# A change to a kernel

A Trainium2 kernel in raw Bass. Each change is traced through the code before it is run; then its result is given, and at the end why.

## The inputs

From the reference program:

~~~python
D_MODEL = 1024
BATCH = 1
SEQ = 256
DEPTH = 1
SSM_WIDTH = D_MODEL
SSM_GROUP = 16
SSM_GROUPS = SSM_WIDTH // SSM_GROUP
SSM_STATE = 64
SSM_CHUNK = 128
DT_MIN = 1e-3
DT_MAX = 1e-1
HEAD_DIM = 64
HEADS_PER_GROUP = D_MODEL // 128
DILATED_GROUPS = ((128, 1), (512, 4), (2048, 16))
N_DIL = len(DILATED_GROUPS)
ATTN_WIDTH = HEADS_PER_GROUP * HEAD_DIM
QKV_WIDTH = N_DIL * ATTN_WIDTH
ROPE_DIM = HEAD_DIM // 4
ROPE_THETA = 500000.0
Q_BLOCK = 128
NEG_INF = -1e30
EPS = 1e-6
SPLITS = (SSM_WIDTH, SSM_WIDTH, QKV_WIDTH, QKV_WIDTH, QKV_WIDTH, ATTN_WIDTH, D_MODEL, D_MODEL)
IN_WIDTH = sum(SPLITS)
HG_HEADS = 4
HG_DK = 128
HG_DV = 128
HG_WIDTH = HG_HEADS * HG_DK
HG_CHUNK = 64
DA_HEADS = 4
DA_HEAD = 64
DA_VDIM = 2 * DA_HEAD
DA_QK_WIDTH = DA_HEADS * 2 * DA_HEAD
DA_WIDTH = DA_HEADS * DA_VDIM
ROPE_THETA_2 = 10000.0
N_GROUPS = 4
EXPERTS_PER_GROUP = 8
N_EXPERTS = N_GROUPS * EXPERTS_PER_GROUP
TOP_K = 2
D_FF_EXPERT = 512
MOE_BLOCK = 128
def setup_inputs(seed=0):
    out = dict(first_inputs(seed))
    for name, value in second_inputs(seed + 1).items():
        if name != "x":
            out[name + "_2"] = value
    return out
def setup_inputs(seed=0):
    import zlib
    import numpy as np
    out = dict(_drawn_inputs(seed))
    spreads = {}
    factors = {'norm_w': 3.113,
     'lam_re': 200.0,
     'lam_im': 2.731,
     'b_re': 2.885,
     'b_im': 4.164,
     'c_im': 2.961,
     'q_norm_w': 3.795,
     'k_norm_w': 4.434,
     'hg_out_norm_2': 28.88,
     'da_k_norm_2': 15.481,
     'da_out_norm_2': 107.351,
     'b_router_group_2': 29.112,
     'b_router_expert_2': 31.856,
     'norm_mix_2': 2.956,
     'da_q_norm_2': 4.734,
     'norm_moe_2': 7.776}
    for name, (base, spread) in spreads.items():
        noise = np.random.default_rng([zlib.crc32(name.encode()), seed]).standard_normal(out[name].shape)
        drawn = base * np.exp(spread * noise) if base else spread * noise
        out[name] = __import__('jax').numpy.asarray(drawn.astype(out[name].dtype))
    for name, factor in factors.items():
        out[name] = (out[name] * factor).astype(out[name].dtype)
    return out
~~~

## The kernel

This version passes the check below. Parts that the changes do not touch are left out, as marked.

~~~python
import math
from contextlib import ExitStack
import numpy as np
import concourse.bass as bass
from concourse import mybir
F32 = mybir.dt.float32
I32 = mybir.dt.int32
ALU = mybir.AluOpType
ACT = mybir.ActivationFunctionType
AX = mybir.AxisListType
P = 128
T = 256
D = 1024
KD = D // P
# ... lines 15 to 65 left out
        self.sem, self.made = sem, 0
def mark(ins, sig):
    sig.made += 1
    ins.then_inc(sig.sem, 1)
    return sig.made
def link(eng, ins, sig):
    eng.wait_ge(sig.sem, mark(ins, sig))
class Banks:
    def __init__(self, tiles, full, free):
        self.tiles, self.full, self.free, self.n = tiles, full, free, len(tiles)
    def tile(self, s):
        return self.tiles[s % self.n]
    def to_fill(self, pe, s):
        if s >= self.n:
            pe.wait_ge(self.free[s % self.n], s // self.n)
    def filled(self, ins, s):
        ins.then_inc(self.full[s % self.n], 1)
    def to_read(self, eng, s):
        eng.wait_ge(self.full[s % self.n], s // self.n + 1)
    def emptied(self, ins, s):
        ins.then_inc(self.free[s % self.n], 1)
    def after_read(self, eng, s):
        eng.wait_ge(self.free[s % self.n], s // self.n + 1)
# ... lines 89 to 96 left out
UNIT = 4096
# ... lines 98 to 106 left out
def dense_of(h):
    return range(sum(HALVES[:h]), sum(HALVES[:h + 1]))
# ... lines 109 to 166 left out
def build(nc, A, out):
    stack = ExitStack()
    with stack:
        def sb(name, shape, dt=F32):
            return stack.enter_context(nc.sbuf_tensor(name, shape, dt))
        def sem(name):
            return stack.enter_context(nc.semaphore(name))
# ... lines 174 to 180 left out
        small = sb("small", [P, 1024])
        psum = stack.enter_context(nc.psum_tensor("psum", [P, 8, 512], F32))
        banks = [psum[:, i, :] for i in range(8)]
# ... lines 184 to 186 left out
        ident = C("ident")
# ... lines 188 to 196 left out
        def bc(ap, shape):
            return ap.to_broadcast(shape)
# ... lines 199 to 213 left out
        def project(pe, w, i, dst, lhs, c0=0):
# ... lines 215 to 218 left out
        def project_part(pe, w, i, dst, lhs, ks, c0=0):
# ... lines 220 to 247 left out
        def load_expert_unit(sp, m, group, half=0, ahead=False):
# ... lines 249 to 266 left out
        work = mem[:, 4 * UNIT:6 * UNIT]
        phase = work[:, 0:1024].rearrange("p (b n) -> p b n", b=2)
        sin_t = work[:, 1024:2048].rearrange("p (b n) -> p b n", b=2)
        cos_t = work[:, 2048:3072].rearrange("p (b n) -> p b n", b=2)
        tmp_a, tmp_b = work[:, 3584:4096], work[:, 4096:4608]
        rot_re, rot_im = work[:, 4608:5120], work[:, 5120:5632]
        scanned = work[:, 5632:7680].rearrange("p (b a n) -> p b a n", b=2, a=2)
        scan_re, scan_im = scanned[:, :, 0, :], scanned[:, :, 1, :]
        pool_tmp = work[:, 7680:8192]
        uT_, BTr_, BTi_, CTr_, CTi_, fa_, fb_, Hr_, Hi_, ptmp2, qT_, kT_, v_ = carve(
            0, [2048, 1024, 1024, 1024, 1024, 512, 512, 1024, 1024, 512, 3072, 3072, 3072])
        uT = uT_.rearrange("p (j t) -> p j t", j=8)
# ... lines 279 to 285 left out
        qT, kT = (b.rearrange("p (g h t) -> p g h t", g=3, h=4) for b in (qT_, kT_))
# ... lines 287 to 293 left out
        stag = [xres[:, :, :].rearrange("p i n -> p (i n)")[:, 0:1024], xres[:, :, :].rearrange("p i n -> p (i n)")[:, 1024:2048],
                xn[:, :, :].rearrange("p i n -> p (i n)")[:, 0:1024]]
        sq_tmp = xn[:, 1, :]
        normw, dskip = C("columns")[:, 0:8], C("columns")[:, 8:16]
        ss = small[:, 16:18]
        rstd = small[:, 18:20]
# ... lines 300 to 308 stand in the diff
        roprn = small[:, 550:566].rearrange("p (i n) -> p i n", i=2)
        ropsin = small[:, 566:582].rearrange("p (i n) -> p i n", i=2)
        ropcos = small[:, 582:598].rearrange("p (i n) -> p i n", i=2)
        hss = [small[:, 972 + 16 * n:988 + 16 * n] for n in range(3)]
        hrs = [small[:, 646 + 16 * n:662 + 16 * n] for n in range(3)]
        rows1 = v_[:, 2048:2304]
# ... lines 315 to 321 stand in the diff
        pj = Banks([banks[0], banks[1]], [sem("pj0_full"), sem("pj1_full")], [sem("pj0_free"), sem("pj1_free")])
# ... lines 323 to 329 stand in the diff
            return PJ_ATT + max(2 * m - 1, 0)
        for name, s in ([(f"u{n}", PJ_U + 4 * n + 3) for n in range(2)]
                        + [(name, PJ_QKV + dense_at(name) + 1) for name in DENSE]
                        + [(f"zs{n}", zs_fill(4 * n + 3)) for n in range(2)]
# ... lines 334 to 340 left out
        act1, dve1, pool1 = Signal(sem("act_step1")), Signal(sem("dve_step1")), Signal(sem("pool_step1"))
# ... lines 342 to 345 left out
        bu_full, bu_free = sem("bu_full"), Signal(sem("bu_free"))
        scan_done, state_ready, y_part = Signal(sem("scan_done")), Signal(sem("state_ready")), sem("y_part")
        y_free = Signal(sem("y_free"))
        sq_ready = sem("sq_ready")
        rope_in, rope_ready = sem("rope_in"), sem("rope_ready")
        hrs_ready, qk_ready, tables_ready = sem("hrs_ready"), Signal(sem("qk_ready")), sem("tables_ready")
# ... lines 352 to 363 left out
        diag2, rows2, square2 = work[:, 0:256], work[:, 256:512], work[:, 512:2560]
        hf_raw = work[:, 2560:3584].rearrange("p (h t) -> p h t", h=4)
        raw2 = area[:, 2048:4096].rearrange("p (k t) -> p k t", k=KD)
        raw2_ready, f_curved = sem("raw2_ready"), sem("f_curved")
        PAIRS = 16
        p_sb = [work[:, 1024 * n:1024 * n + 1024].rearrange("p (w n) -> p w n", w=2) for n in range(2)]
        pT = [work[:, 2048 + 1024 * n:3072 + 1024 * n].rearrange("p (w n) -> p w n", w=2) for n in range(2)]
        oT = work[:, 4608:5632].rearrange("p (j t) -> p j t", j=4)
        gate_a = work[:, 5632:6656].rearrange("p (j t) -> p j t", j=4)
# ... lines 373 to 378 left out
        zt = [work[:, 6656 + 256 * n:6912 + 256 * n] for n in range(2)]
# ... lines 380 to 392 left out
        def att_fills(a):
            return range(TP_ATT + 2 * a, TP_ATT + 2 * a + 2)
        def sync_of_first_layer(sp):
# ... lines 396 to 399 left out
            for n, dst in enumerate((BTr_, BTi_)):
                sp.dma_start(dst, A["ssm_b"][n]).then_inc(bt_in, 16)
            load_unit(sp, 1)
            for n in range(2):
                sp.dma_start(c_raw[n], A["ssm_c"][n]).then_inc(ct_in, 16)
            sp.dma_start(con[:, NCONST1:], A["constants"][:, NCONST1:]).then_inc(con2_in, 16)
            for n in range(2, 2 + len(DENSE) + 2):
# ... lines 407 to 413 stand in the diff
                sp.dma_start(dst, src, **kw).then_inc(par2_in, 16)
            for r in range(2):
                load(lb2[:, r], A["hg_lb_2"][r].rearrange("(k p) -> p k", p=P), allow_slow_non_contiguous=True)
            load(hgain, A["hg_out_norm_2"][0].partition_broadcast(P))
# ... lines 418 to 423 left out
        def gpsimd_of_first_layer(pool):
            pool.wait_ge(ct_in, 32)
            pool.wait_ge(prm_ready, 1)
            f_re, f_nim = (bc(prm[:, a, :].unsqueeze(2), [P, 32, 32]) for a in (FRE, NFIM))
            by_state = lambda ap: ap.rearrange("p (t n) -> p t n", t=32)
            cr, ci, t0, t1 = (by_state(a) for a in (*c_raw, *c_tmp))
            for dst, x0, x1, op in ((CTr_, f_re, f_nim, ALU.add), (CTi_, f_nim, f_re, ALU.subtract)):
                mark(pool.tensor_tensor(t0, cr, x0, ALU.mult), c_step)
                link(pool, pool.tensor_tensor(t1, ci, x1, ALU.mult), c_step)
                ins = pool.tensor_tensor(by_state(dst), t0, t1, op)
                link(pool, ins, c_step)
            pool.tensor_copy(prm[:, T1, 0:1], prm[:, FRE, 0:1]).then_inc(c_scaled, 1)
            for pr in range(PAIRS):
                b = pr % 2
                pool.wait_ge(scan_done.sem, pr + 1)
                if pr >= 4:
                    pool.wait_ge(y_part, pr // 2 - 1)
                hr, hi = Hr[pr % 4], Hi[pr % 4]
                link(pool, pool.tensor_tensor(hr, cos_t[:, b], scan_re[:, b], ALU.mult), pool1)
                link(pool, pool.tensor_tensor(pool_tmp, sin_t[:, b], scan_im[:, b], ALU.mult), pool1)
                link(pool, pool.tensor_tensor(hr, hr, pool_tmp, ALU.subtract), pool1)
# ... lines 445 to 450 stand in the diff
            act.dma_start(qk_col, A["qk_columns"]).then_inc(misc_in, 16)
            act.dma_start(posi[:, :], A["att_positions"]).then_inc(misc_in, 16)
            act.wait_ge(con_in, 16)
            act.activation(prm[:, DT, :], given[:, DT, :], ACT.Exp).then_inc(dt_ready, 1)
# ... lines 455 to 461 left out
            tp.to_read(act, TP_X)
            tp.emptied(act.activation(rows1, tp.tile(TP_X)[:, 0:256], ACT.Sqrt, scale=1.0 / D, bias=eps), TP_X)
# ... lines 464 to 466 left out
            def take_u(j):
                pj.to_read(act, PJ_U + j)
                pj.emptied(act.activation(uT[:, j, :], pj.tile(j)[:, 0:256], ACT.Copy), PJ_U + j)
            def trig(pr):
                b = pr % 2
                act.wait_ge(phase_ready.sem, pr + 1)
                if pr >= 2:
                    act.wait_ge(state_ready.sem, pr - 1)
                act.activation(decay[:, b, :, 1:256], bc(mag_c[:, 2 * pr:2 * pr + 2].unsqueeze(2), [P, 2, 255]), ACT.Copy)
                mark(act.activation(sin_t[:, b], phase[:, b], ACT.Abs, bias=quarter_off), act1)
                link(act, act.activation(cos_t[:, b], phase[:, b], ACT.Abs), act1)
                mark(act.activation(sin_t[:, b], sin_t[:, b], ACT.Abs, bias=half_off), act1)
# ... lines 479 to 490 left out
            act.activation(ropsin, ropang, ACT.Sin)
            link(act, act.activation(roprn, ropang, ACT.Abs), act1)
            act.activation(ropcos, roprn, ACT.Sin, scale=-1.0, bias=halfpi).then_inc(rope_ready, 1)
# ... lines 494 to 503 left out
                ins.then_inc(p_ready, 1)
            for h in range(STEPS):
                if h == STEPS - 1:
                    gelu_tanh(0)
                    exponentials(0)
                if 2 <= h + 1 < PAIRS:
                    trig(h + 1)
                for d in dense_of(h):
                    name, i = DENSE[d // 2], d % 2
                    s = PJ_QKV + d
                    pj.to_read(act, s)
                    c = int(name[-1])
                    if name[:-1] in "qk":
# ... lines 517 to 523 stand in the diff
                    else:
                        dst = (th_s if name[:-1] == "rs" else th_a)[:, i, 512 * c:512 * c + 512]
                    pj.emptied(act.activation(dst, pj.tile(s)[:, :], ACT.Copy), s)
                    if name[:-1] in "qk":
                        pj.after_read(act, s)
                        for n in range(8 * i, 8 * i + 8):
                            ins = act.activation(sq_tmp[:, 64 * n:64 * n + 64], stag[u % 3][:, 64 * n:64 * n + 64], ACT.Square,
                                                 accum_out=hss[u % 3][:, n:n + 1])
                        if i == 1:
# ... lines 533 to 545 stand in the diff
                if a:
                    exponentials(a)
                pj.to_read(act, zs_fill(a))
                if a >= 2:
                    pj.after_read(act, zs_fill(a - 2))
                act.activation(zt[a % 2], pj.tile(zs_fill(a))[:, 0:256], ACT.Tanh, scale=0.5).then_inc(zt_ready, 1)
                if a >= 2:
                    pj.to_read(act, att_fill(a - 2))
                for w, s in enumerate(att_fills(a)):
                    tp.to_read(act, s)
                    tp.emptied(act.activation(pT[a % 2][:, w], tp.tile(s)[:, :], ACT.Copy), s)
# ... lines 557 to 560 left out
            for m in range(8):
                s = PJ_GLU + m
                pj.to_read(act, s)
# ... lines 564 to 567 left out
                pj.emptied(act.activation(zt[m % 2], pj.tile(s)[:, 0:256], ACT.Tanh, scale=0.25), s)
            for j in range(4):
                s = PJ_ZA + j
                pj.to_read(act, s)
# ... lines 572 to 575 left out
            for s in range(TP_M, TP_M + 4):
                tp.to_read(act, s)
                n = s - TP_M
                tp.emptied(act.activation(mT_[:, 512 * n:512 * n + 512], tp.tile(s)[:, :], ACT.Copy, scale=1.0 / 16), s)
# ... lines 580 to 584 left out
            for n in range(4):
# ... lines 586 to 589 left out
                if n == 1:
                    act.wait_ge(xT2_full, 1)
                    for k in range(4):
                        act.activation(raw2[:, k, :], banks[4 + k // 2][:, 256 * (k % 2):256 * (k % 2) + 256], ACT.Copy,
# ... lines 594 to 597 left out
            act.activation(rows2, banks[2][:, 0:256], ACT.Copy).then_inc(rows2_ready, 1)
        def tensor_of_first_layer(pe):
            pe.wait_ge(con_in, 16)
            for n in range(6):
                pe.matmul(banks[7][:, 0:256], ident, con[:, 0:256], start=True, stop=True)
            for k in range(KD):
                pe.wait_ge(sq_done, k // 2 + 1)
                ins = pe.matmul(tp.tile(TP_X)[:, 0:256], C("ones"), squares[:, 256 * k:256 * k + 256], start=(k == 0), stop=(k == KD - 1))
            tp.filled(ins, TP_X)
            def project_u(n, m):
# ... lines 608 to 613 left out
                pj.to_fill(pe, s)
                for k in range(KD):
                    if s == 0:
                        pe.wait_ge(raw_ready, k + 1)
                    elif s == 1:
# ... lines 619 to 650 stand in the diff
                    for w in range(2):
                        r = slice(64 * w, 64 * w + 64)
                        ins = pe.matmul(banks[4 + 2 * (a % 2) + w][:, at:at + keys.stop - keys.start],
                                        qT[r, g, j, P * i:P * i + P], kT[r, g, j, keys], start=True, stop=True)
                ins.then_inc(s_full, 1)
            for m in range(4):
# ... lines 657 to 699 stand in the diff
                        ins = pe.transpose(tp.tile(s)[:, P * c:P * c + P], p_sb[a % 2][:, w, P * c:P * c + P], ident)
                    tp.filled(ins, s)
            def weigh_values(a):
                for s in att_fills(a):
                    tp.after_read(pe, s)
                j, i = heads_and_tile(a)
                s = att_fill(a)
                pj.to_fill(pe, s)
                for c, (tile, g) in enumerate(((0, 0), (1, 0), (i, 1), (i, 2))):
# ... lines 709 to 712 left out
                pj.filled(ins, s)
            for s in range(2):
                pj.after_read(pe, PJ_QKV + 24 + s)
            for a in range(ATT_STEPS):
# ... lines 717 to 719 left out
                pj.to_fill(pe, zs_fill(a))
                pj.filled(project_t(pe, w, a % 4, pj.tile(zs_fill(a))[:, 0:256], hT), zs_fill(a))
# ... lines 722 to 725 left out
            def project_all(names, first, lhs):
                for n, name in enumerate(names):
                    w = unit_ready(pe, name)
                    for i in range(2):
                        s = first + 2 * n + i
                        pj.to_fill(pe, s)
                        pj.filled(project(pe, w, i, pj.tile(s)[:, :], lhs), s)
            pe.wait_ge(g_ready, 2)
            for m in range(8):
                w = unit_ready(pe, f"glu{m // 4}")
                pj.to_fill(pe, PJ_GLU + m)
                pj.filled(project_t(pe, w, m % 4, pj.tile(PJ_GLU + m)[:, 0:256], uT), PJ_GLU + m)
            w = unit_ready(pe, "za")
            for j in range(4):
                pj.to_fill(pe, PJ_ZA + j)
                pj.filled(project_t(pe, w, j, pj.tile(PJ_ZA + j)[:, 0:256], hT), PJ_ZA + j)
# ... lines 742 to 745 left out
            for n in range(4):
                s = PJ_AO + n
                pj.to_fill(pe, s)
                pj.filled(project(pe, w, n % 2, pj.tile(s)[:, :], oaT, c0=512 * (n // 2)), s)
            for s in range(TP_M, TP_M + 4):
                pe.wait_ge(m_done, 2 if s < TP_M + 2 else 4)
# ... lines 752 to 763 left out
            for n in range(4):
# ... lines 765 to 771 left out
                pj.filled(project_part(pe, w, n % 2, pj.tile(s)[:, :], mT, range(4, KD)), s)
# ... lines 773 to 782 left out
        def vector_of_first_layer(dve):
# ... lines 784 to 789 left out
            dve.tensor_tensor(frac_c, R(LIDT), R(RN), ALU.subtract).then_inc(decay_in, 1)
# ... lines 791 to 795 left out
            def scale_rows():
# ... lines 797 to 802 left out
                pj.emptied(dve.tensor_tensor(uT[:, 0, :], pj.tile(PJ_U)[:, 0:256], rows1, ALU.mult), PJ_U)
# ... lines 804 to 812 left out
            link(dve, dve.tensor_scalar(fa_[:, 0:32], ang16, ROUND, ROUND, ALU.add, ALU.subtract), dve1)
            link(dve, dve.tensor_tensor(ang16, ang16, fa_[:, 0:32], ALU.subtract), dve1)
            link(dve, dve.tensor_copy(ang_c, ang16), dve1)
            link(dve, dve.tensor_tensor(fa, bc(ang_c.unsqueeze(2), [P, 32, 16]), it, ALU.mult), dve1)
            link(dve, dve.tensor_scalar(setup_tmp, fa, ROUND, ROUND, ALU.add, ALU.subtract), dve1)
            link(dve, dve.tensor_tensor(fa, fa, setup_tmp, ALU.subtract), dve1)
            def decay_factors():
# ... lines 820 to 826 left out
                link(dve, dve.tensor_scalar(R(NR), R(ABR), 1.0, None, ALU.subtract), dve1)
# ... lines 828 to 833 left out
                link(dve, dve.tensor_tensor(R(T3), R(T4), R(T3), ALU.subtract), dve1)
                dve.tensor_tensor(R(NFIM), R(T3), R(RDEN), ALU.mult).then_inc(prm_ready, 1)
            def rope_angles():
# ... lines 837 to 841 left out
                link(dve, dve.tensor_scalar(roprn, roprn, ROUND, ROUND, ALU.add, ALU.subtract), dve1)
# ... lines 843 to 850 left out
            def angle_sums(pr):
                b = pr % 2
                if pr >= 2:
                    dve.wait_ge(trig_ready.sem, pr - 1)
                ph = phase[:, b].rearrange("p (w a b) -> p w a b", w=2, a=16)
                mark(dve.tensor_tensor(ph, bc(fa[:, 2 * pr:2 * pr + 2, :].unsqueeze(3), [P, 2, 16, 16]),
                                       bc(fb[:, 2 * pr:2 * pr + 2, :].unsqueeze(2), [P, 2, 16, 16]), ALU.add), phase_ready)
            def rotate_and_scan(pr):
# ... lines 859 to 867 stand in the diff
                after(by_sin)
                by_cos = mark(dve.tensor_tensor(bur, two(cos_t[:, b]), bur, ALU.mult), dve1)
                after(by_sin + 1)
                mark(dve.tensor_tensor(bui, two(cos_t[:, b]), bui, ALU.mult), dve1)
                after(by_cos)
                rotated = mark(dve.tensor_tensor(two(rot_re), two(tmp_b), bur, ALU.add), dve1)
                after(by_cos + 1)
                mark(dve.tensor_tensor(two(rot_im), bui, two(tmp_a), ALU.subtract), bu_free)
                after(rotated)
                if pr >= 2:
                    dve.wait_ge(state_ready.sem, pr - 1)
                for part, (dst, src) in enumerate(((scan_re, rot_re), (scan_im, rot_im))):
                    if part:
                        dve.wait_ge(bu_free.sem, pr + 1)
                    ins = dve.tensor_tensor_scan(out=dst[:, b], data0=decay_[:, 512 * b:512 * b + 512], data1=src, initial=0.0,
                                                 op0=ALU.mult, op1=ALU.add)
                link(dve, ins, scan_done)
# ... lines 885 to 907 stand in the diff
            decay_factors()
            for pr in range(PAIRS):
                rotate_and_scan(pr)
# ... lines 911 to 918 stand in the diff
                    for s in range(2):
                        pj.after_read(dve, PJ_U + 6 + s)
                if pr >= 3 and pr % 2 == 1 and (pr - 3) // 2 < 6:
                    norm_rope((pr - 3) // 2)
                if pr >= 3 and pr % 2 == 1:
                    skip((pr - 3) // 2)
# ... lines 925 to 930 left out
            def mask_and_max(a):
                j, i = heads_and_tile(a)
                dve.wait_ge(s_full, a + 1)
                if a >= 2:
                    for s in att_fills(a - 2):
                        tp.to_read(dve, s)
                link(dve, dve.scalar_tensor_tensor(out=p_sb[a % 2], in0=psum[:, 4 + 2 * (a % 2):6 + 2 * (a % 2), :], scalar=ATT_SCALE,
                                                   in1=bc(C(f"mask{i}").unsqueeze(1), [P, 2, 512]), op0=ALU.mult, op1=ALU.add), s_free)
# ... lines 939 to 948 left out
            def take_output(a):
                j, i = heads_and_tile(a)
                s = att_fill(a)
                pj.to_read(dve, s)
                pj.emptied(dve.tensor_copy(oT[:, j, :].rearrange("p (n r) -> p r n", r=2)[:, i, :], pj.tile(s)[:, 0:P]), s)
# ... lines 954 to 957 left out
            for a in range(ATT_STEPS):
# ... lines 959 to 963 left out
                pj.emptied(dve.scalar_tensor_tensor(out=zs2[:, a, :], in0=zt[a % 2], scalar=1.0, in1=pj.tile(s)[:, 0:256],
# ... lines 965 to 982 left out
            for j in range(4):
                s = PJ_ZA + j
                dve.wait_ge(th_za, j + 1)
                pj.emptied(dve.scalar_tensor_tensor(out=gate_a[:, j, :], in0=gate_a[:, j, :], scalar=1.0, in1=pj.tile(s)[:, 0:256],
# ... lines 987 to 989 left out
            for n in range(4):
# ... lines 991 to 994 left out
                pj.emptied(dve.scalar_tensor_tensor(out=m_tok[:, i, c], in0=th_s[:, i, c], scalar=1.0, in1=pj.tile(s)[:, :],
                                                    op0=ALU.add, op1=ALU.mult), s)
            for n in range(4):
# ... lines 998 to 1002 left out
                pj.emptied(dve.scalar_tensor_tensor(out=th_a[:, i, c], in0=th_a[:, i, c], scalar=1.0, in1=pj.tile(s)[:, :],
# ... lines 1004 to 1009 left out
            dve.tensor_tensor(lb2, lb2, bc(lbm.unsqueeze(1), [P, 2, 4]), ALU.subtract).then_inc(lbe_in, 1)
# ... lines 1011 to 1014 left out
            for n in range(4):
# ... lines 1016 to 1018 left out
                pj.emptied(dve.tensor_tensor(xres[:, i, c], xres[:, i, c], pj.tile(s)[:, :], ALU.add), s)
# ... lines 1020 to 1037 left out
            dve.tensor_tensor(diag2.rearrange("p (i n) -> p i n", i=2), bc(ident.unsqueeze(1), [P, 2, P]),
                              bc(rstd2.unsqueeze(2), [P, 2, P]), ALU.mult).then_inc(diag2_ready, 1)
            dve.wait_ge(rows2_ready, 1)
            dve.wait_ge(raw2_ready, KD)
            dve.tensor_tensor(hT[:, :, :], raw2, bc(rows2.unsqueeze(1), [P, KD, T]), ALU.mult).then_inc(hT2_ready, 1)
# ... lines 1043 to 1113 left out
        def turned_x(eng, s):
            c, i = divmod(s - TP_R, 2)
            dst, src = hT[:, 4 * c:4 * c + 4, P * i:P * i + P], tp.tile(s).rearrange("p (k t) -> p k t", k=4)
# ... lines 1117 to 1195 left out
        def scalar_of_experts(act):
            act.wait_ge(rstd3_ready, 1)
            for i in range(2):
                act.activation(xn[:, i, :], xres[:, i, :], ACT.Copy, scale=rstd3[:, i:i + 1]).then_inc(xn3_ready, 1)
# ... lines 1200 to 1203 left out
            def group(it, g, s, half):
                act.wait_ge(selT_full, it + 1)
                act.activation(selT_, banks[6][:, 0:256], ACT.Copy).then_inc(selT_ready, 1)
# ... lines 1207 to 1209 left out
                act.activation(hidT_, banks[7], ACT.Copy, scale=0.5).then_inc(hidT_ready, 1)
                act.wait_ge(left_full, it + 1)
                act.activation(y_[:, 512:768], banks[3][:, 0:256], ACT.Copy).then_inc(y_high, 1)
                act.wait_ge(unit_used, it * UNITS + 12)
                act.activation(y_[:, 768:1024], banks[1][:, 0:256], ACT.Copy).then_inc(y_high, 1)
            sweeps_over_groups(act, group)
        def tensor_of_experts(pe):
# ... lines 1217 to 1226 left out
            def unit_of_pair(it, half, m):
# ... lines 1228 to 1230 left out
                pe.wait_ge(slot_loaded[s], (it - half) // 2 * (16 * loads) + 16 * (earlier_loads[s] + (u + 5) // NSEM_RING))
# ... lines 1232 to 1341 left out
        def vector_of_experts(dve):
# ... lines 1343 to 1369 left out
            dve.tensor_tensor(by_group(aexp), bc(s8.unsqueeze(2), [P, 2, 4, 8]), of_group, ALU.mult).then_inc(chosen, 1)
            dve.tensor_tensor(gexp, lgg, b2(gmax, 4), ALU.subtract).then_inc(exp_in3, 1)
            dve.tensor_tensor(ediff, m2nd, m1, ALU.subtract).then_inc(exp_in3, 1)
# ... lines 1373 to 1378 left out
            def take_gathered(it, half_of, signal):
                ks = slice(4 * half_of, 4 * half_of + 4)
                dve.wait_ge(gather_full, it * 2 + (half_of + 1))
                dve.tensor_tensor(xgT[:, ks, :], banks[4 + half_of].rearrange("p (k s) -> p k s", k=4),
                                  bc(gainc[:, ks].unsqueeze(2), [P, 4, P]), ALU.mult).then_inc(signal, 1)
            select(slice(0, GROUP_OF)).then_inc(sel_ready, 1)
# ... lines 1385 to 1402 left out
            def group(it, g, s, half):
# ... lines 1404 to 1407 left out
                dve.tensor_tensor(selw, sel, bc(wexp[:, :, four].unsqueeze(3), [P, 2, 4, SLOTS]), ALU.mult).then_inc(selw_ready, 1)
# ... lines 1409 to 1420 left out
                for n, (i, at, width) in enumerate(ADDITIONS):
                    dst = xres[:, i, at:at + width]
                    dve.wait_ge(combined, it * len(ADDITIONS) + (n + 1))
                    dve.tensor_tensor(dst, dst, total(n), ALU.add).then_inc(added, 1)
                dve.wait_ge(added, it * len(ADDITIONS) + len(ADDITIONS))
            def next_places(s):
                step(dve.tensor_scalar(place[:, :, 0:EXPERTS], place[:, :, 0:EXPERTS], float(SLOTS), None, ALU.subtract))
                select(slice(0, GROUP_OF)).then_inc(shifted, 1)
            def first_places():
                step(dve.tensor_tensor(place[:, :, 0:EXPERTS], aexp, first_place, ALU.mult))
                select(slice(2 * GROUP_OF, 3 * GROUP_OF)).then_inc(restored, 1)
# ... lines 1432 to 1436 left out
        def _(sp):
# ... lines 1438 to 1443 left out
            def load_router(dst, src, **kw):
                sp.dma_start(dst, src, **kw).then_inc(router_in, 16)
# ... lines 1446 to 1474 left out
        def _(act):
# ... lines 1476 to 1479 left out
            for h in range(4):
                pj.to_read(act, PJ_HQ + h)
                pj.emptied(act.activation(hq_t[:, h, :], pj.tile(PJ_HQ + h)[:, 0:256], ACT.Copy), PJ_HQ + h)
            act.wait_ge(f_ready, 1)
            act.activation(b_, f_, ACT.Ln).then_inc(ln_ready, 1)
            def evacuate(dst, s):
                pj.to_read(act, s)
                pj.emptied(act.activation(dst, pj.tile(s)[:, :], ACT.Copy), s)
# ... lines 1488 to 1500 left out
            def evacuate_turned(dst, first, n, scale=1.0):
                for s in range(first, first + n):
                    tp.to_read(act, s)
                    at = 512 * (s - first)
                    tp.emptied(act.activation(dst[:, at:at + 512], tp.tile(s)[:, :], ACT.Copy, scale=scale), s)
# ... lines 1506 to 1517 left out
            for a, h, q, nk in da_pieces():
# ... lines 1519 to 1531 left out
                dst = (th_hg, th_da)[a // 4][:, a % 2, 512 * (a % 4 // 2):512 * (a % 4 // 2) + 512]
                pj.emptied(act.activation(dst, pj.tile(s)[:, :], ACT.Tanh, scale=0.5), s)
# ... lines 1534 to 1538 left out
                tp.emptied(act.activation(daT_sb[a % 2][:, 0:nk], tp.tile(da_turned(a))[:, 0:nk], ACT.Copy), da_turned(a))
# ... lines 1540 to 1557 left out
        def _(pe):
            tensor_of_first_layer(pe)
            def turn(first, n_fills, blocks):
# ... lines 1561 to 1584 left out
            for m in range(4):
                pj.to_fill(pe, PJ_HQ + m)
                pj.filled(project_t(pe, w, m, pj.tile(PJ_HQ + m)[:, 0:256], hT), PJ_HQ + m)
            def project_all(names, first, lhs):
                for n, name in enumerate(names):
                    w = unit_ready(pe, name)
                    for i in range(2):
                        s = first + 2 * n + i
                        pj.to_fill(pe, s)
                        pj.filled(project(pe, w, i, pj.tile(s)[:, :], lhs), s)
# ... lines 1595 to 1605 left out
            for i in range(2):
                for h, c in ((h, 2 * i + odd) for h in range(4) for odd in range(2)):
                    half = slice(64 * (c % 2), 64 * (c % 2) + 64)
# ... lines 1609 to 1615 left out
            for h, c in [(h, c) for h in range(4) for c in range(2)] + [(h, 2) for h in range(4)]:
                half, i = slice(64 * (c % 2), 64 * (c % 2) + 64), c // 2
# ... lines 1618 to 1622 left out
            for i in range(2):
# ... lines 1624 to 1626 left out
                for h in range(4):
                    for c in (2 * i, 2 * i + 1):
                        half = slice(64 * (c % 2), 64 * (c % 2) + 64)
                        ins = pe.matmul(pj.tile(s)[half, P * h:P * h + P], st[half, h, i, :], hi_tok[half, i, P * h:P * h + P],
                                        start=True, stop=(c == 0))
                    for c in (2 * i, 2 * i + 1):
                        half = slice(64 * (c % 2), 64 * (c % 2) + 64)
# ... lines 1634 to 1667 left out
            for a, h, q, nk in pieces:
# ... lines 1669 to 1676 left out
                pj.filled(project_part(pe, w, a % 2, pj.tile(s)[:, :], hT, range(3, KD)), s)
# ... lines 1678 to 1684 left out
            for n in range(4):
# ... lines 1686 to 1693 left out
                pj.filled(project_part(pe, w, n % 2, pj.tile(s)[:, :], hgT, range(2, 4), c0=512 * (n // 2)), s)
# ... lines 1695 to 1737 left out
        def _(dve):
# ... lines 1739 to 1755 left out
            dve.tensor_tensor(by_chunk(k_end_diff), bv, bc(bv[:, :, 63:64], [P, 16, 64]), ALU.subtract).then_inc(diff_ready, 1)
# ... lines 1757 to 1791 left out
            dve.tensor_tensor(sv, sv, bc(C("tri64").unsqueeze(1), [P, 8, 64]), ALU.mult).then_inc(st_ready, 1)
# ... lines 1793 to 1870 left out
            dve.tensor_tensor(wr, wr, bc(gainc.unsqueeze(2), [P, KD, 36]), ALU.mult).then_inc(wr_ready, 1)
# ... lines 1872 to 1918 left out
~~~

## The check

Each version is built for the chip and then run in the instruction-level simulator with its race detector on. The run must end, and the outputs must be finite and agree with the reference within bounds. A version can fail by a data race, a semaphore race, a deadlock, NaN or inf, wrong values, a read of memory that it has not written, or a refusal by the build. The simulator fills memory that was never written with NaN and refuses most reads of bytes that still belong to an earlier tile. The race detector takes semaphore waits and drains, with what follows from them, as order. Queue order serves between TensorE's matmuls and transposes, except in the row-tile case below; on another engine it does not order a compute instruction's write after an earlier compute instruction's read, whatever the distance. It also counts as data races, when nothing orders them, two engines on one PSUM bank and 32-partition quadrant, reads included; two matmuls from different row tiles of one tiling mode into one bank and quadrant; and two Pool instructions in which different Q7 cores both read or both write the same 16 partitions, the cores being counted from each operand's start partition. A wait on an engine's compute instruction covers its earlier compute instructions. Most reads of SBUF or PSUM bytes last written under another tensor's name are refused, padding included.

## Change 1, to the kernel above

~~~diff
--- before.py
+++ after.py
@@ -300,9 +300,9 @@
         pst = small[:, 20:148].rearrange("p (a t) -> p a t", a=4)
         mag_c, ang_c, frac_c = (pst[:, a, :] for a in range(3))
         qkw = small[:, 148:244].rearrange("p (c n) -> p c n", c=6)
-        rope_tmp = [small[:, 244 + 128 * n:372 + 128 * n] for n in range(2)]
+        rope_tmp = [small[:, 244:500], small[:, 700:956]]
         qk_col = small[:, 694:700]
-        rope_by_gain = work[:, 3072:3456].rearrange("p (a c i n) -> p a c i n", a=4, c=6, i=2)
+        rope_by_gain = work[:, 3072:3456].rearrange("p (a c i n) -> p a c i n", a=2, c=6, i=2)
         posi = sb("posi", [P, 2], I32)
         posf = small[:, 532:534]
         ropang = small[:, 534:550].rearrange("p (i n) -> p i n", i=2)
@@ -315,7 +315,6 @@
         x_turned = xn[:, :, :].rearrange("p i n -> p (i n)").rearrange("p (k t) -> p k t", k=KD)
         raw = xres[:, :, :].rearrange("p i n -> p (i n)").rearrange("p (k t) -> p k t", k=KD)
         squares = work[:, 5632:7680]
-        ropt = small[:, 700:956].rearrange("p (n m) -> p n m", n=2)
         mx = small[:, 640:642]
         sm = small[:, 642:644]
         rs = small[:, 644:646]
@@ -323,7 +322,8 @@
         tp = Banks([banks[2], banks[3]], [sem("tp0_full"), sem("tp1_full")], [sem("tp0_free"), sem("tp1_free")])
         PJ_U, PJ_QKV, PJ_ATT, PJ_GLU, PJ_ZA, PJ_SO, PJ_AO, PJ_WO, PJ_END1 = (
             0, 8, 34, 50, 58, 62, 66, 70, 74)
-        TP_X, TP_QK, TP_ATT, TP_M, TP_END1 = 0, 1, 13, 29, 33
+        TP_X, TP_ATT, TP_M, TP_END1 = 0, 1, 17, 21
+        tq = Banks([banks[2]], [sem("tq_full")], [sem("tq_free")])
         def att_fill(a):
             return PJ_ATT + min(2 * a + 2, 15)
         def zs_fill(m):
@@ -407,7 +407,7 @@
                 load_unit(sp, n)
             sp.wait_ge(qk_ready.sem, 6)
             for s in range(2):
-                tp.after_read(sp, TP_QK + 10 + s)
+                tq.after_read(sp, 10 + s)
             sp.dma_start(xres[:, :, :], A["x"][0].rearrange("(i p) n -> p i n", p=P)).then_inc(xre_in, 16)
             sp.wait_ge(y_free.sem, 8)
             def load(dst, src, **kw):
@@ -445,6 +445,8 @@
                 link(pool, pool.tensor_tensor(hi, cos_t[:, b], scan_im[:, b], ALU.mult), pool1)
                 link(pool, pool.tensor_tensor(ptmp2, sin_t[:, b], scan_re[:, b], ALU.mult), pool1)
                 link(pool, pool.tensor_tensor(hi, hi, ptmp2, ALU.add), state_ready)
+        def turned_in(h):
+            return h - 5 if 0 <= h - 5 < 12 else None
         def scalar_of_first_layer(act):
             for c, name in enumerate(("q_norm_w", "k_norm_w")):
                 act.dma_start(qkw[:, 3 * c:3 * c + 3, :], A[name][0, :, 0:16].partition_broadcast(P)).then_inc(misc_in, 16)
@@ -517,7 +519,7 @@
                         u = 3 * "qk".index(name[:-1]) + c
                         if u >= 3:
                             for q in range(2):
-                                tp.to_read(act, TP_QK + 2 * (u - 3) + q)
+                                tq.to_read(act, 2 * (u - 3) + q)
                         dst = stag[u % 3][:, 512 * i:512 * i + 512]
                     elif name[:-1] == "v":
                         dst = v_tok[:, i, c, :]
@@ -533,13 +535,12 @@
                             ins.then_inc(sq_ready, 1)
                             act.wait_ge(sq_ready, u + 1)
                             act.activation(hrs[u % 3], hss[u % 3], ACT.Sqrt, scale=1.0 / HD, bias=eps).then_inc(hrs_ready, 1)
-                if h >= 5 and h % 2 == 1 and (h - 5) // 2 < 6:
-                    w = (h - 5) // 2
-                    dst = (qT, kT)[w // 3][:, w % 3]
-                    for q in range(2):
-                        s = TP_QK + 2 * w + q
-                        tp.to_read(act, s)
-                        tp.emptied(act.activation(dst[:, 2 * q:2 * q + 2, :].rearrange("p h t -> p (h t)"), tp.tile(s)[:, :], ACT.Copy,
+                    s = turned_in(h)
+                    if s is not None and d == dense_of(h)[0]:
+                        w, q = divmod(s, 2)
+                        dst = (qT, kT)[w // 3][:, w % 3]
+                        tq.to_read(act, s)
+                        tq.emptied(act.activation(dst[:, 2 * q:2 * q + 2, :].rearrange("p h t -> p (h t)"), tq.tile(s)[:, :], ACT.Copy,
                                                   scale=qk_col[:, w:w + 1]), s)
             gelu_tanh(1)
             for a in range(ATT_STEPS):
@@ -619,32 +620,28 @@
                         pe.wait_ge(hT_ready, k + 1)
                     ins = pe.matmul(pj.tile(s)[:, 0:256], w[:, m, k, :], (hT if s else raw)[:, k, :], start=(k == 0), stop=(k == KD - 1))
                 pj.filled(ins, s)
-            def inputs_of_pair(pr):
-                if pr >= 1:
-                    pe.wait_ge(bu_free.sem, pr)
-                j = pr // 2
+            def inputs_of_two_pairs(j):
+                if j >= 1:
+                    pe.wait_ge(bu_free.sem, 2 * j)
                 for n, BT in enumerate((BTr, BTi)):
-                    for w in range(2):
-                        q = 2 * (pr % 2) + w
+                    for q in range(4):
                         r = slice(32 * q, 32 * q + 32)
-                        ins = pe.matmul(banks[4 + w][:, 256 * n:256 * n + 256], BT[r, j, :], uT[r, j, :], start=True, stop=True)
+                        ins = pe.matmul(banks[4 + q][:, 256 * n:256 * n + 256], BT[r, j, :], uT[r, j, :], start=True, stop=True)
                 ins.then_inc(bu_full, 1)
             def outputs_of_two_pairs(j):
                 pe.wait_ge(state_ready.sem, 2 * j + 2)
-                if j >= 2:
-                    pe.wait_ge(y_free.sem, j - 1)
+                if j >= 1:
+                    pe.wait_ge(y_free.sem, j)
                 for n, (CT, H) in enumerate(((CTr, Hr), (CTi, Hi))):
                     for q in range(4):
                         h = H[(2 * j + q // 2) % 4]
-                        ins = pe.matmul(banks[6 + j % 2][32 * q:32 * q + 32, 0:256], CT[:, j, 32 * q:32 * q + 32],
+                        ins = pe.matmul(banks[3][32 * q:32 * q + 32, 0:256], CT[:, j, 32 * q:32 * q + 32],
                                         h[:, 256 * (q % 2):256 * (q % 2) + 256], start=(n == 0), stop=(n == 1), tile_position=(0, 32 * q))
                 ins.then_inc(y_part, 1)
             def scores(a):
                 if a == 0:
                     pe.wait_ge(bu_free.sem, PAIRS)
-                elif a == 1:
-                    pe.wait_ge(y_free.sem, 8)
-                else:
+                elif a >= 2:
                     pe.wait_ge(s_free.sem, a - 1)
                 j, i = heads_and_tile(a)
                 for g, at, keys in ((0, 0, slice(0, T)), (1, T, slice(P * i, P * i + P)), (2, T + P, slice(P * i, P * i + P))):
@@ -657,43 +654,42 @@
                 project_u(0, m)
             pe.wait_ge(bt_in, 32)
             pj.after_read(pe, PJ_U)
-            inputs_of_pair(0)
+            inputs_of_two_pairs(0)
             for m in range(4):
                 project_u(1, m)
-                if m == 1:
-                    inputs_of_pair(1)
             for s in range(2):
                 pj.after_read(pe, PJ_U + 6 + s)
             pe.wait_ge(c_scaled, 1)
             for h in range(STEPS):
-                if 2 <= h < PAIRS:
-                    inputs_of_pair(h)
+                if h % 2 == 0 and 2 <= h < PAIRS:
+                    inputs_of_two_pairs(h // 2)
                 for d in dense_of(h):
                     if h == STEPS - 1 and d == dense_of(h)[1]:
                         outputs_of_two_pairs(PAIRS // 2 - 1)
                         for s in range(2):
-                            tp.after_read(pe, TP_QK + 10 + s)
+                            tq.after_read(pe, 10 + s)
                         scores(0)
                     w = unit_ready(pe, DENSE[d // 2])
                     s = PJ_QKV + d
                     pj.to_fill(pe, s)
                     of_tokens = project_att if DENSE[d // 2][0] in "qkv" else lambda *of: project(*of, hT)
                     pj.filled(of_tokens(pe, w, d % 2, pj.tile(s)[:, :]), s)
+                    s = turned_in(h)
+                    if s is not None and d == dense_of(h)[0]:
+                        w, q = divmod(s, 2)
+                        pe.wait_ge(qk_ready.sem, w + 1)
+                        tq.to_fill(pe, s)
+                        for hp in range(2):
+                            for i2 in range(2):
+                                ins = pe.transpose(tq.tile(s)[:, 256 * hp + P * i2:256 * hp + P * i2 + P],
+                                                   stag[w % 3][:, 512 * i2 + P * (2 * q + hp):512 * i2 + P * (2 * q + hp) + P], ident)
+                        tq.filled(ins, s)
                 if h % 2 == 1 and 3 <= h < STEPS - 1:
                     outputs_of_two_pairs((h - 3) // 2)
-                if h >= 5 and h % 2 == 1 and (h - 5) // 2 < 6:
-                    w = (h - 5) // 2
-                    pe.wait_ge(qk_ready.sem, w + 1)
-                    for q in range(2):
-                        s = TP_QK + 2 * w + q
-                        tp.to_fill(pe, s)
-                        for hp in range(2):
-                            for i2 in range(2):
-                                ins = pe.transpose(tp.tile(s)[:, 256 * hp + P * i2:256 * hp + P * i2 + P],
-                                                   stag[w % 3][:, 512 * i2 + P * (2 * q + hp):512 * i2 + P * (2 * q + hp) + P], ident)
-                        tp.filled(ins, s)
             def turn_p(a):
                 pe.wait_ge(pn_ready, a + 1)
+                if a == 0:
+                    pe.wait_ge(y_free.sem, 8)
                 for w, s in enumerate(att_fills(a)):
                     tp.to_fill(pe, s)
                     for c in range(4):
@@ -859,9 +855,10 @@
                 b = pr % 2
                 if pr + 1 < PAIRS:
                     angle_sums(pr + 1)
-                dve.wait_ge(bu_full, pr + 1)
+                dve.wait_ge(bu_full, pr // 2 + 1)
                 dve.wait_ge(trig_ready.sem, pr + 1)
-                bur, bui = psum[:, 4:6, 0:256], psum[:, 4:6, 256:512]
+                inputs = psum[:, 4 + 2 * b:6 + 2 * b]
+                bur, bui = inputs[:, :, 0:256], inputs[:, :, 256:512]
                 two = lambda ap: ap.rearrange("p (w n) -> p w n", w=2)
                 by_sin = mark(dve.tensor_tensor(two(tmp_a), two(sin_t[:, b]), bur, ALU.mult), dve1)
                 mark(dve.tensor_tensor(two(tmp_b), two(sin_t[:, b]), bui, ALU.mult), dve1)
@@ -885,23 +882,20 @@
             def skip(j):
                 dve.wait_ge(y_part, j + 1)
                 link(dve, dve.scalar_tensor_tensor(out=uT[:, j, :], in0=uT[:, j, :], scalar=dskip[:, j:j + 1],
-                                                   in1=banks[6 + j % 2][:, 0:256], op0=ALU.mult, op1=ALU.add), y_free)
+                                                   in1=banks[3][:, 0:256], op0=ALU.mult, op1=ALU.add), y_free)
             def norm_rope(w):
                 x4 = stag[w % 3].rearrange("p (i h n) -> p i h n", i=2, h=8)
                 x3 = stag[w % 3].rearrange("p (h n) -> p h n", h=16)
                 dve.wait_ge(hrs_ready, w + 1)
                 link(dve, dve.reciprocal(hrs[w % 3], hrs[w % 3]), dve1)
                 link(dve, dve.tensor_tensor(x3, x3, bc(hrs[w % 3].unsqueeze(2), [P, 16, 64]), ALU.mult), dve1)
-                t0, t1 = (ropt[:, n, :].rearrange("p (i h n) -> p i h n", i=2, h=8) for n in range(2))
-                cos1, sin2, cos2, sin1 = (bc(rope_by_gain[:, a, w].unsqueeze(2), [P, 2, 8, 8]) for a in range(4))
-                x1, x2 = x4[:, :, :, 0:8], x4[:, :, :, 8:16]
-                t2, t3 = (a.rearrange("p (i h n) -> p i h n", i=2, h=8) for a in rope_tmp)
-                mark(dve.tensor_tensor(t0, x1, cos1, ALU.mult), dve1)
-                mark(dve.tensor_tensor(t1, x2, sin2, ALU.mult), dve1)
-                mark(dve.tensor_tensor(t2, x2, cos2, ALU.mult), dve1)
-                link(dve, dve.tensor_tensor(t3, x1, sin1, ALU.mult), dve1)
-                mark(dve.tensor_tensor(x1, t0, t1, ALU.subtract), dve1)
-                link(dve, dve.tensor_tensor(x2, t2, t3, ALU.add), qk_ready)
+                by_cos, by_sin = (a.rearrange("p (i h n) -> p i h n", i=2, h=8) for a in rope_tmp)
+                cosines, sines = (bc(rope_by_gain[:, a, w].unsqueeze(2), [P, 2, 8, 16]) for a in range(2))
+                x, lo, hi = x4[:, :, :, 0:16], slice(0, 8), slice(8, 16)
+                mark(dve.tensor_tensor(by_cos, x, cosines, ALU.mult), dve1)
+                link(dve, dve.tensor_tensor(by_sin, x, sines, ALU.mult), dve1)
+                mark(dve.tensor_tensor(x[:, :, :, lo], by_cos[:, :, :, lo], by_sin[:, :, :, hi], ALU.subtract), dve1)
+                link(dve, dve.tensor_tensor(x[:, :, :, hi], by_cos[:, :, :, hi], by_sin[:, :, :, lo], ALU.add), qk_ready)
             link(dve, dve.memset(decay[:, :, :, 0:1], 0.0), dve1)
             angle_sums(0)
             rope_angles()
@@ -911,8 +905,8 @@
                 if pr == 3:
                     dve.wait_ge(rope_ready, 1)
                     dve.wait_ge(con2_in, 16)
-                    for a, (turn, half) in enumerate(((ropcos, 0), (ropsin, 1), (ropcos, 1), (ropsin, 0))):
-                        ins = dve.tensor_tensor(rope_by_gain[:, a], bc(turn.unsqueeze(1), [P, 6, 2, 8]),
+                    for a, turn, half in ((0, ropcos, 0), (0, ropcos, 1), (1, ropsin, 0), (1, ropsin, 1)):
+                        ins = dve.tensor_tensor(rope_by_gain[:, a, :, :, 8 * half:8 * half + 8], bc(turn.unsqueeze(1), [P, 6, 2, 8]),
                                                 bc(qkw[:, :, 8 * half:8 * half + 8].unsqueeze(2), [P, 6, 2, 8]), ALU.mult)
                     ins.then_inc(tables_ready, 1)
                     dve.wait_ge(tables_ready, 1)
~~~

### Trace

1. Hunks in order.
 - `rope_tmp` becomes two 256-column pieces of `small` (244:500, 700:956); `rope_by_gain` is viewed with a=2.
 - `ropt` is dropped.
 - `TP_QK` is dropped, so TP_ATT/TP_M/TP_END1 are 1/17/21; a one-bank ring `tq` on bank 2 is added.
 - SP waits on `tq`.
 - `turned_in(h)` is added.
 - ACT's stag wait and evacuation of the turned q/k use `tq`, one fill per step inside the dense loop.
 - PE: inputs of two pairs into banks 4..7; y in bank 3; scores(1) loses its y_free wait; transposes move into the dense loop; `turn_p(0)` gains y_free 8.
 - DVE: `bu_full` threshold, bank pair by `b`, `skip` from bank 3, four-op `norm_rope`, new table build.

2. Rope storage. 384 columns over 2·6·2 leave n=16. 244:500 ends before 532 (`posf`), and 700:956 lies between `qk_col` (694:700) and `hss` (972). The views [P,2,8,16] hold 256 elements. Neither `rope_tmp` piece overlaps another printed name in `small`.

3. Rope tables and arithmetic. Rows are a=0: cos·gain for halves 0 and 1; a=1: sin·gain for both. All four writes are disjoint, and `ins.then_inc(tables_ready, 1)` on the last is waited for, so all 16 columns are written before norm_rope(0). New low half: x1·cos·g0 − x2·sin·g1; the old one was t0 (half 0) − t1 (half 1), the same. High half: x2·cos·g1 + x1·sin·g0, the same.
 DVE hazards: the second product is `link`ed on dve1, so both products are complete before x is overwritten. The last add is `link`ed on qk_ready, so x is written and the temporaries read before the next w. Operands have three free dims, all SBUF fp32.

4. Inputs. For j=0, q=0..3: rows 32q, bank 4+q, columns 0:256 then 256:512. Do different row tiles share a bank? `banks[4 + q]` gives each row tile its own bank. The second start=True clears bits, not data, and neither half accumulates. Bank 7 also took the warm-up matmuls, but those precede on PE.
 DVE pr=0 waits bu_full 1 and reads banks 4,5; pr=1 waits 1 and reads 6,7, which are pairs 2j and 2j+1 with q=2b+w. pr=15 waits 8; j runs 0..7, so 8 increments.
 Refill: j=1 at h=2 waits bu_free 2, j=7 at h=14 waits 14. bu_free is marked by the rot_im op, after the op reading bur, so both banks of each earlier pair are done.
 uT[:,0] is covered by `pj.after_read(pe, PJ_U)`; later groups come after `PJ_U + 6 + s`.

5. y in bank 3. outputs(j) waits y_free ≥ j, i.e. skip(j−1) done. j=1 at h=5 needs skip(0) in DVE pr=3, which needs y_part 1 from h=3. Is there a cycle? skip(0) follows norm_rope(0), which needs hrs_ready 1 from ACT. The turn at h=5 already needs qk_ready 1 from the same norm_rope. A middle trip, j=4 at h=11, needs skip(3) at pr=9, whose inputs come at h=8. Last: outputs(7) waits y_free 7, skip(6) at pr=15. Pool's `y_part, pr // 2 - 1` at pr=4 needs outputs(0). No cycle appears.
 Bank 3 next receives tp fill 1: `tp.to_fill` at s=1 waits for nothing, but `pe.wait_ge(y_free.sem, 8)` stands before it.

6. tp counts. TP_X=0 uses bank 2; attention fills are 1..16. Fill 1: full[1] ≥ 1 and no earlier increment. Fill 2: free[0] ≥ 1, from TP_X; reader full[0] ≥ 2. Starts 1, 17, 21 have the same parity as 13, 29, 33, so banks agree. Bank 2 between: tq fill 11 is read before `tq.after_read(pe, 10 + s)` (thresholds 11, 12) lets PE on. Before tq fill 0, ACT's read of TP_X produced `rows1`, which DVE used in `scale_rows`; PE's qk_ready 1 wait follows that DVE work.

7. Turns. s=h−5 for h=5..16; h=5: w0 q0; h=6: w0 q1; h=10: w2 q1; h=15: w5 q0; h=16: w5 q1. qk_ready wanted at h=16 is 6, given at pr=13. tq.to_fill(s) wants ACT to have emptied s−1, at its step h−1. PE projects the first dense half, then turns; ACT evacuates that half, then reads the turn: matching order. Rebinding `s`, `w`, `q`, `dst` happens after their last use in each trip. `i` is not rebound.

8. Can ACT block on stag? u=3 waits for turns 0 and 1, so it must fall in step 6 or later; u=4 in 8, u=5 in 10. The old code turned w at the end of h=5+2w, so units from step 6, 8, 10 were its natural places too. At step 6, even as the first half: PE fills that half, turn 0 was emptied in ACT's step 5, turn 1 goes in, ACT proceeds. Only a u=3 alone in step 5 would block. DENSE and HALVES are left out.

9. Must each step 5..16 hold a dense half? Otherwise `dense_of(h)[0]` is never met and a turn is lost. 26 halves (PJ_QKV 8 to 34) allow at least one per step; HALVES is left out.

10. Last step. ACT runs `exponentials(0)` before its dense loop at STEPS−1, and that depends on scores(0), which waits for turn 11's read at h=16. If STEPS were 17, this would be a deadlock. The guard `h % 2 == 1 and 3 <= h < STEPS - 1`, beside the separate outputs(7), excludes something only if h=17 exists: with STEPS=17 the largest odd h is 15 anyway. That points to STEPS=18, where turn 11 is read in step 16, one before the last. Its definition is left out.

11. scores. a=0 writes banks 4,5 after bu_free 16; a=1 writes 6,7, last used by pair 15, which the same wait covers. y no longer sits there, so the dropped y_free wait guards nothing in those banks. p_sb[1] overlays sin_t: DVE writes it after s_full, which follows PE's state_ready 16, so Pool's reads are finished. SP's reload of xres follows qk_ready 6 and tq fills 10, 11 read.

12. Weighing. No printed line yields a race, wrong value or uninitialised read. The remaining risk is a deadlock around turn 11 or u=3, resting on left-out STEPS, HALVES and DENSE; the printed guard favours 18 steps. The riskiest new access is y's bank 3 passing to the attention transposes, closed by `pe.wait_ge(y_free.sem, 8)`. The forecast is a pass.

Verdict before the run: it passes the check (chance of passing: 79 in 100).

### Result

The version passed the check. It also gave the right result on a Trainium2 chip.

## Why change 1 passed

A near version deadlocked:

~~~text
DeadlockException: Deadlock detected!
simulate(): machine quiescent with 26 timeline(s) still parked — deadlock:
  core 0 I-1143: parked on SemWait { wait: SyncWait { sync_type: semaphore, id: 123, ant_name: Some("tq_full"), wait_mode: sem_ge_imm, wait_value: Some(2), wait_reg: None }, receive_overhead_ns: 8 }
  core 0 I-2100: parked on SemWait { wait: SyncWait { sync_type: semaphore, id: 124, ant_name: Some("tq_free"), wait_mode: sem_ge_imm, wait_value: Some(1), wait_reg: None }, receive_overhead_ns: 29 }
[cut]
~~~

From that version to this one:

~~~diff
--- before.py
+++ after.py
@@ -511,5 +511,5 @@
                 if 2 <= h + 1 < PAIRS:
                     trig(h + 1)
-                for n, d in enumerate(dense_of(h)):
+                for d in dense_of(h):
                     name, i = DENSE[d // 2], d % 2
                     s = PJ_QKV + d
@@ -537,5 +537,5 @@
                             act.activation(hrs[u % 3], hss[u % 3], ACT.Sqrt, scale=1.0 / HD, bias=eps).then_inc(hrs_ready, 1)
                     s = turned_in(h)
-                    if s is not None and n == 0:
+                    if s is not None and d == dense_of(h)[0]:
                         w, q = divmod(s, 2)
                         dst = (qT, kT)[w // 3][:, w % 3]
@@ -664,5 +664,5 @@
                 if h % 2 == 0 and 2 <= h < PAIRS:
                     inputs_of_two_pairs(h // 2)
-                for n, d in enumerate(dense_of(h)):
+                for d in dense_of(h):
                     if h == STEPS - 1 and d == dense_of(h)[1]:
                         outputs_of_two_pairs(PAIRS // 2 - 1)
@@ -676,5 +676,5 @@
                     pj.filled(of_tokens(pe, w, d % 2, pj.tile(s)[:, :]), s)
                     s = turned_in(h)
-                    if s is not None and n == 0:
+                    if s is not None and d == dense_of(h)[0]:
                         w, q = divmod(s, 2)
                         pe.wait_ge(qk_ready.sem, w + 1)
~~~

Each turn needs one PE fill and one ACT read. Both are gated by `d == dense_of(h)[0]`, and nothing printed in either loop rebinds `d`.

The near version tested `n == 0` under `for n, d in enumerate(dense_of(h))`. On ACT, a q or k half then runs `for n in range(8 * i, 8 * i + 8):`, which leaves `n` at 7 or 15, so the test fails whenever the first half of a step is a q or k half. The printed PE loop does not rebind `n`, so PE still fills. This is a Python rule read from the code.

The message fits. `tq` has one bank, so turn 1's `to_fill` waits for `tq_free` at 1, which only the emptying of turn 0 can give. The other parked wait, `tq_full` at 2, is a read of turn 1. The message names no engine, but every printed `tq.to_read` is on ACT, in the `u >= 3` stag wait or in the turn read. ACT had therefore skipped the read of turn 0: the two versions differ only in the gate, and with `d` that read takes place. DENSE is left out, but this implies that the first half of step 5 is a q or k half. With `d`, turn 0 is emptied in step 5 and turn 1 follows in step 6.

Step order matters as well: scores(0) waits for turn 11, which must be read before ACT's last-step `exponentials(0)`.

The trace in hindsight. Step 7 decided it: fill and read pair up on each step's first half. It checked rebinding of `s`, `w`, `q`, `dst` and `i`, but not of `d`, the gate itself, nor the ACT loop's `n`.

Step 8 is false in "Only a u=3 alone in step 5 would block": a u=3 half that is first in step 5 blocks whether or not others follow, because it waits for turn 1 before turn 0 is emptied; one in an earlier step blocks too. Its "must fall in step 6 or later" is too strong: as the second and last half of step 5, after turn 0 is emptied, a u=3 half waits only for PE's turn 1 in step 6.

Steps 8, 9 and 10 rested on the left-out DENSE, HALVES and STEPS. The pass settles these doubts: no such u=3 placement occurs, every turn finds a dense half, and STEPS is not 17.

To carry over. When a paired fill and read are moved into loops on two engines and gated by a loop variable, check in each body whether an inner loop rebinds that variable before the test; with a one-bank ring, a single skipped read stops both engines.
